# A change to a kernel

A Trainium2 kernel in raw Bass. Each change is traced through the code before it is run; then its result is given, and at the end why.

## The inputs

From the reference program:

~~~python
D_MODEL = 1024
BATCH = 1
SEQ = 256
DEPTH = 2
N_A = DEPTH // 2
N_B = DEPTH - N_A
H_A = 16
NOPE_A = 64
ROPE_A = 32
V_A = 64
Q_LORA = 768
KV_LORA = 256
WIDTH_A = H_A * V_A
QBLOCK = 128
H_B = 16
HD_B = 64
WIDTH_B = H_B * HD_B
MOBA_BLOCK = 256
MOBA_TOPK = 3
QCHUNK = 8
THETA = 10000.0
LN_EPS = 1e-5
RMS_EPS = 1e-6
ALPHA = (2 * DEPTH) ** 0.25
BETA = (8 * DEPTH) ** (-0.25)
DEPTH_2 = 1
EPS = 1e-6
GRID_W = 64
D_MIX = D_MODEL
GLA_HEADS = 4
GLA_DK = 64
GLA_DV = 128
GLA_KEY_WIDTH = GLA_HEADS * GLA_DK
GLA_WIDTH = GLA_HEADS * GLA_DV
GLA_GATE_RANK = 16
GLA_GATE_NORM = 16.0
GLA_CHUNK = 64
ATT_HEADS = 8
ATT_KV_HEADS = 2
ATT_HEAD_DIM = 64
ATT_WIDTH = ATT_HEADS * ATT_HEAD_DIM
ATT_KV_WIDTH = ATT_KV_HEADS * ATT_HEAD_DIM
Q_BLOCK = 128
ROPE_THETA = 10000.0
N_GROUPS = 8
EXPERTS_PER_GROUP = 8
N_EXPERTS = N_GROUPS * EXPERTS_PER_GROUP
TOP_K = 2
D_EXPERT = 512
MOE_BLOCK = 128
D_IN = 2336
_drawn_inputs = setup_inputs
def setup_inputs(seed=0):
    out = dict(first_inputs(seed))
    for name, value in second_inputs(seed + 1).items():
        if name != "x":
            out[name + "_2"] = value
    return out
def setup_inputs(seed=0):
    import zlib
    import numpy as np
    out = dict(_drawn_inputs(seed))
    spreads = {}
    factors = {'mla_q_norm': 8.0,
     'mla_kv_norm': 8.0,
     'gla_up_fwd_bias_2': 3.324,
     'gla_up_bwd_bias_2': 2.951,
     'gla_out_gain_2': 6.815,
     'q_norm_gain_2': 3.028,
     'k_norm_gain_2': 4.171,
     'att_out_gain_2': 3.177,
     'norm2_gain_2': 2.891,
     'b_group_2': 6.954,
     'b_expert_2': 8.0,
     'final_gain_2': 2.834}
    for name, (base, spread) in spreads.items():
        noise = np.random.default_rng([zlib.crc32(name.encode()), seed]).standard_normal(out[name].shape)
        drawn = base * np.exp(spread * noise) if base else spread * noise
        out[name] = __import__('jax').numpy.asarray(drawn.astype(out[name].dtype))
    for name, factor in factors.items():
        out[name] = (out[name] * factor).astype(out[name].dtype)
    return out
~~~

## The kernel

This version passes the check below. Parts that the changes do not touch are left out, as marked.

~~~python
from contextlib import ExitStack
import numpy as np
import concourse.bass as bass
from concourse import mybir
ALU = mybir.AluOpType
ACT = mybir.ActivationFunctionType
AX = mybir.AxisListType
F32 = mybir.dt.float32
F32R = mybir.dt.float32r
BF16 = mybir.dt.bfloat16
I32 = mybir.dt.int32
P = 128
D = 1024
SEQ = 256
TILES = SEQ // P
KD = D // P
# ... lines 17 to 32 left out
NE = NG * EPG
FE = 512
SLOTS = 32
GROUP = 4
ROUNDS = NE // GROUP
PASSES = SEQ // SLOTS
BIG = 1e30
RING = 6
FRONT = 4
FRONT_SLOT = (4, 0, 2, 3)
SLOT = 4096
LAG = 2
BLOCKS = (
# ... lines 46 to 69 left out
JOB = {job: n for n, job in enumerate(JOBS)}
def block_of(job):
    name, b, _ = job
    first = min(i for i, x in enumerate(BLOCKS) if x[0] == name)
    if (name, b) == ("moba_w_kv", 3):
        return first + 7
    return first if name == "mla_w_ukv" else first + b
LAST_JOB = [max(n for n, job in enumerate(JOBS) if block_of(job) == b) for b in range(len(BLOCKS))]
# ... lines 78 to 93 left out
for _n, (_name, _w) in enumerate((("mla", 4), ("ln0t0", 1), ("ln0t1", 1), ("ln1t0", 1), ("ln1t1", 1),
# ... lines 95 to 102 left out
def shape_constants():
# ... lines 104 to 121 left out
    src, dst = i[:, None], i[None, :]
# ... lines 123 to 125 left out
    out = {
# ... lines 127 to 136 left out
        "iota": np.tile(np.arange(1, SLOTS + 1), (P, 1)),
# ... lines 138 to 146 left out
def build(nc, t):
    where, const_cols = const_layout()
    with ExitStack() as ctx:
        def sb(name, shape, dt=F32):
            return ctx.enter_context(nc.sbuf_tensor(name, shape, dt))
        def sem(name):
            return ctx.enter_context(nc.semaphore(name))
        bank = [ctx.enter_context(nc.psum_tensor(f"bank{i}", [P, 512], F32)) for i in range(8)]
# ... lines 155 to 167 left out
        ring = sb("ring", [P, RING, SLOT])
        ring_lo = shared("ring_lo", [P, RING, SLOT], ring_at)
        consts = sb("consts", [P, const_cols])
        res = sb("res", [P, TILES, D])
# ... lines 172 to 174 left out
        expert_area = nc.alloc_sbuf_tensor_at("expert_area", [P, KD * SEQ], F32, offset=xt_at)
# ... lines 176 to 179 left out
        gate = within_spare("gate", [P, TILES, D], 0)
# ... lines 181 to 184 left out
        pair_probs_t = [within_spare(f"pair_probs_t{n}", [P, 512], at) for n, at in enumerate((3072, 3584, SLOT + 2752, SLOT + 3264))]
        latent_row = within_spare("latent_row", [P, D], 3072)
# ... lines 187 to 194 left out
        wide = sb("wide", [P, TILES, D])
        mixed_lo = shared("mixed_lo", [P, TILES, D], wide_at)
        val_at = aligned()
        val = sb("val", [P, TILES, D])
        stage_at = aligned()
        stage = sb("stage", [P, 4, 512])
        early_down = nc.alloc_sbuf_tensor_at("early_down", [P, SLOT], F32, offset=val_at)
# ... lines 202 to 208 left out
        values_hi = [shared(f"values_hi{n}", [P, SLOT // 2], at) for n, at in enumerate((qk_at, val_at))]
        stage_hi = [shared(f"stage_hi{n}", [P, SLOT // 2], at) for n, at in enumerate((qk_at + 4 * 6144, stage_at))]
        latents_hi = [shared(f"latents_hi{n}", [P, SLOT // 2], at) for n, at in enumerate((wide_at, spare_at + 8192))]
# ... lines 212 to 248 left out
        state_b = val[:, :, 512:1024].rearrange("p t (a e) -> p t a e", a=2)
        att_q = gate[:, :, 512:1024]
        key_rows = wide[:, :, 0:320]
        k_padded = gate[:, :, 512:1024]
        group_probs_t = [probs_t.rearrange("p a b -> p (a b)"), tmp[:, 0, 0:512]]
        up_w = probs[0:33, 2:4, :].rearrange("p a b -> p (a b)")
        masked = wide[:, :, 512:1024]
        masked_back = tmp[:, :, 0:512]
        final_row = tmp[:, 1, :]
        extra = qk.rearrange("p (m n) -> p m n", m=2)
        picked = expert_area[:, 0:1024].rearrange("p (c s) -> p c s", c=KD)
        weighted = expert_area[:, 1280:1536].rearrange("p (t s) -> p t s", t=2)
        back = expert_area[:, 1536:1792]
        picked_pairs = expert_area[:, 0:1024].rearrange("p (c s) -> p c s", c=2 * KD)
# ... lines 263 to 273 stand in the diff
        top1, best1, top1_negative, top2, best2, ratio = (small[:, a:a + 2] for a in (168, 170, 172, 174, 176, 178))
        share, share1, share2 = (small[:, a:a + 2] for a in (180, 182, 184))
        logits = small[:, 0:2 * (NG + NE)].rearrange("p (t n) -> p t n", t=TILES)
        routing = tmp[:, 0, :].rearrange("p (t n) -> p t n", t=TILES)
        g_work, g_low = routing[:, :, 0:NG], routing[:, :, NG:2 * NG]
        work1, hot1, second, work2, chosen, part2 = (routing[:, :, a:a + NE] for a in (16, 80, 144, 208, 272, 336))
        q_scale = small[:, 192:194]
        logit_bank = bank[6:8]
        ranks_in = [bank[6][:, P:P + NE], bank[2][:, 0:NE]]
        counts_in = bank[3][:, 0:NE]
        routed = wide.rearrange("p t (c k) -> p t c k", c=KD)
        last_weighted = tmp[:, 0, 0:4 * P].rearrange("p (e t s) -> p e t s", e=2, t=TILES)
        last_back = tmp[:, 0, 4 * P:8 * P]
        first_stream = tmp[:, 1, :].rearrange("p (c s) -> p c s", c=KD)
        last_out = [weighted.rearrange("p t s -> p (t s)"), onehot.rearrange("p t s -> p (t s)")]
        final_sum = [[bank[4], bank[5]], [bank[6], bank[7]]]
        final_gain = early_down[0:1, 0:D]
        idle_bank = bank[1]
        hidden_in = bank[2][:, 0:2 * P]
        hidden_pair_in = [hidden_in, bank[0][:, 0:2 * P]]
        first_set = ring[:, 0:4, :].rearrange("p (m k) n -> p m (k n)", m=2)
        weight_sets = [first_set, second_set]
        back_in, down_in = bank[3][:, 0:2 * P], bank[3][:, 2 * P:4 * P]
# ... lines 297 to 364 left out
        logits_in_psum = sem("logits_in_psum")
        mask_ready = sem("mask_ready")
        tops_ready = sem("tops_ready")
        gates_exp = sem("gates_exp")
        logits_taken = sem("logits_taken")
        rank_moved = sem("rank_moved")
        ranks_in_psum = sem("ranks_in_psum")
        total_in_psum = sem("total_in_psum")
        routing_ready = sem("routing_ready")
        first_gate_up_landed = [sem(f"first_gate_up_landed{i}") for i in range(GROUP)]
        first_down_landed = [sem(f"first_down_landed{i}") for i in range(GROUP)]
        first_part_used = sem("first_part_used")
        second_gate_up_landed = [sem(f"second_gate_up_landed{i}") for i in range(GROUP)]
# ... lines 378 to 383 stand in the diff
        back_in_psum = sem("back_in_psum")
        back_ready = sem("back_ready")
        hidden_in_psum = sem("hidden_in_psum")
        silu_done = sem("silu_done")
        hidden_ready = sem("hidden_ready")
        hidden_t_ready = sem("hidden_t_ready")
        down_in_psum = sem("down_in_psum")
        down_drained_act = sem("down_drained_act")
        down_drained_dve = sem("down_drained_dve")
        last_gate_up_landed = [sem(f"last_gate_up_landed{i}") for i in range(2)]
        last_down_landed = [sem(f"last_down_landed{i}") for i in range(3)]
        row_in_psum = sem("row_in_psum")
        row_ready = sem("row_ready")
# ... lines 397 to 419 left out
        ALL_SUMS = 4 * (ROUNDS * PASSES - 1)
# ... lines 421 to 463 left out
        def piece_of(b, piece):
            size = BLOCKS[b][1] // 2 * BLOCKS[b][3]
            k = 2 * SPLIT.index(b) + piece + 4
            if BLOCKS[b][0] == "mla_w_ukv":
                at = slice(1024 * piece, 1024 * piece + 1024)
                w, lo = (a[:, slot_of(b), :].rearrange("p (c n) -> p c n", c=2)[:, :, at] for a in (ring, ring_lo))
                return k, w, lo, hi_of(b, piece).rearrange("p (c n) -> p c n", c=2)
            at = slice(size * piece, size * (piece + 1))
            return k, ring[:, slot_of(b), at], ring_lo[:, slot_of(b), at], hi_of(b, piece)
        def quarter_of(i, b=0):
            at = slice(1024 * i, 1024 * i + 1024)
            return ring[:, slot_of(b), at], ring_lo[:, slot_of(b), at], ring_lo[:, (5, 1)[b], at]
# ... lines 476 to 492 left out
        def _(sp):
# ... lines 494 to 496 left out
            for i in range(4):
                if i < 3:
                    part = (slice(0, 256), slice(256, 512), slice(512, D))[i]
# ... lines 500 to 502 left out
            def load_small():
                for at, src in ((slice(0, Q_LORA), t["mla_q_norm"]), (slice(Q_LORA, D), t["mla_kv_norm"])):
# ... lines 505 to 528 left out
            for b, (name, kc, first, n) in enumerate(BLOCKS):
# ... lines 530 to 534 left out
                src = (w if name == "moba_w_kv" else w[0])[:, first:first + n].rearrange("(c p) n -> p c n", p=P)
                dst = ring[:, slot_of(b), 0:kc * n].rearrange("p (c n) -> p c n", c=kc)
# ... lines 537 to 542 left out
            def gate_or_up(name, e, dst, signal):
                src = t[name][0, bass.ds(e, 1)].rearrange("e (p c) f -> p (e c f)", c=KD)
                sp.dma_start(dst, src).then_inc(signal, 16)
            def down(e, dst, signal):
                src = t["w_down_2"][0, bass.ds(e, 1)].rearrange("e (p k) n -> p (e k n)", k=4)
                sp.dma_start(dst, src).then_inc(signal, 16)
            def load_expert(e, parity, gate_up_free, down_free):
                gate_up_free()
                for k, name in enumerate(("w_gate_2", "w_up_2")):
                    gate_or_up(name, e, ring[:, 2 * parity + k, :], gate_up_landed[parity])
                down_free()
                down(e, ring[:, 4 + parity, :], down_landed[parity])
            def load_pair(e, q, frees):
                for name, k, free in (("w_gate_2", 0, frees[0]), ("w_up_2", 1, frees[1])):
# ... lines 557 to 565 stand in the diff
                return lambda: sp.wait_ge(hidden_in_psum, count)
            def down_taken(count):
                return lambda: sp.wait_ge(down_in_psum, count)
            def load_further_experts(first, rounds, before=0):
                with sp.Fori(0, rounds) as r:
                    for i in range(GROUP):
                        taken = before + first + GROUP * r + (GROUP - 1 + i)
                        load_expert(GROUP * r + (first + GROUP + i), i % 2, hidden_taken(taken), down_taken(taken))
            def load_further_pairs(first, rounds):
                with sp.Fori(0, rounds) as r:
# ... lines 576 to 583 stand in the diff
                hidden_taken(e - 1)()
                for half in range(2):
                    at = slice(4 * half, 4 * half + 4)
                    for k, name in enumerate(("w_gate_2", "w_up_2")):
                        src = t[name][0, e].rearrange("(p c) f -> p c f", c=KD)
                        sp.dma_start(gate_up[:, k, at], src[:, at]).then_inc(last_gate_up_landed[half], 16)
                down_taken(e - 1)()
                src = t["w_down_2"][0, e].rearrange("(p k) n -> p (k n)", k=4)
                for n, ks in enumerate(LAST_DOWN):
                    at = slice(D * ks[0], D * (ks[-1] + 1))
                    sp.dma_start(ring[:, 5, at], src[:, at]).then_inc(last_down_landed[n], 16)
            def load_late_down(n):
                if n == 0:
                    sp.wait_ge(logits_in_psum, 1)
# ... lines 598 to 602 left out
                src = t["w_down_2"][0, 3].rearrange("(p k) n -> p k n", k=4)
                sp.dma_start(late_down[n], src[:, n, :]).then_inc(first_down_landed[3], 16)
            def load_first_experts():
                projected("w_in_2", 3)
                gate_or_up("w_gate_2", 0, ring[:, 0, :], first_gate_up_landed[0])
                projected("w_in_2", 4)
                down(0, ring[:, 2, :], first_down_landed[0])
                sp.wait_ge(decay_in_psum, 2)
                sp.wait_ge(gqa_ready, 2)
                gate_or_up("w_up_2", 3, spare[:, 1, :], first_gate_up_landed[3])
                sp.wait_ge(gla_intra, 2)
                down(2, early_down[:], first_down_landed[2])
                gate_or_up("w_up_2", 1, extra[:, 1, :], first_gate_up_landed[1])
                sp.wait_ge(scores_in_psum, UNIT0["g"] + UNITS_G)
                gate_or_up("w_gate_2", 1, extra[:, 0, :], first_gate_up_landed[1])
                sp.wait_ge(gla_gated, 2)
                sp.wait_ge(out_in_psum, OUT0["g"] + TILES)
                gate_or_up("w_gate_2", 3, spare[:, 0, :], first_gate_up_landed[3])
                projected("w_out_2", 0)
                down(1, ring[:, 5, :], first_down_landed[1])
                gate_or_up("w_gate_2", 2, ring[:, 3, :], first_gate_up_landed[2])
                load_late_down(0)
                projected("w_out_2", 1)
                gate_or_up("w_up_2", 0, ring[:, 1, :], first_gate_up_landed[0])
                gate_or_up("w_up_2", 2, ring[:, 4, :], first_gate_up_landed[2])
# ... lines 628 to 630 left out
            for part in range(4):
                if part < 3:
                    sp.wait_ge(first_part_used, part + 1)
                else:
                    hidden_taken(1)()
                at = slice(1024 * part, 1024 * part + 1024)
                for k, name in enumerate(("w_gate_2", "w_up_2")):
                    sp.dma_start(ring[:, k, at], t[name][0, 4].rearrange("(p c) f -> p (c f)", c=KD)[:, at]).then_inc(
# ... lines 639 to 641 left out
            down_taken(1)()
            down(5, ring[:, 2, :], second_down_landed[1])
            hidden_taken(2)()
            for k, name in enumerate(("w_gate_2", "w_up_2")):
                gate_or_up(name, 6, extra[:, k, :], second_gate_up_landed[2])
            down_taken(2)()
            down(4, ring[:, 5, :], second_down_landed[0])
            hidden_taken(3)()
            for k, name in enumerate(("w_gate_2", "w_up_2")):
                gate_or_up(name, 5, ring[:, 3 + k, :], second_gate_up_landed[1])
            down_taken(3)()
            down(6, early_down[:], second_down_landed[2])
            hidden_taken(4)()
            for k, name in enumerate(("w_gate_2", "w_up_2")):
                gate_or_up(name, 7, spare[:, k, :], second_gate_up_landed[3])
            down_taken(5)()
            down(7, ring[:, 5, :], second_down_landed[3])
# ... lines 659 to 670 stand in the diff
            most = sp.value_load(largest[0:1, 0:1], min_val=0, max_val=SEQ)
            with sp.If(most > SLOTS):
                with sp.Fori(1, PASSES) as p:
                    for e in range(GROUP):
                        load_expert(e, e % 2, hidden_taken(NE * p + (e - 1)), down_taken(NE * p + (e - 1)))
                    load_further_experts(0, ROUNDS - 1, NE * p)
            for n, (tile, at) in enumerate(((0, 0), (0, 512), (1, 512))):
                half = slice(at, at + 512)
                sp.wait_ge(out_ready, n + 1)
                sp.dma_start(t["out"][0, tile * P:(tile + 1) * P, half], wide[:, tile, half]).then_inc(out_stored, 16)
            sp.wait_ge(out_stored, 16 * 4)
        @block.gpsimd
        def _(pool):
# ... lines 684 to 707 left out
            def queries_in():
# ... lines 709 to 711 left out
                for n, (tile, way) in enumerate([(i, j) for i in range(TILES) for j in range(2)]):
# ... lines 713 to 733 left out
        def _(act):
# ... lines 735 to 774 left out
            def split_hi(b, piece, chunks=range(4)):
                k, w, _, hi = piece_of(b, piece)
                if piece == 0 and chunks[0] == 0:
# ... lines 778 to 783 left out
                else:
                    n, first_gain = BLOCKS[b][3], WEIGHT_GAIN[BLOCKS[b][0]] + 4 * piece
                    for c in chunks:
                        gain = gain_cols[:, first_gain + c:first_gain + c + 1]
                        last = nc.scalar.mul(hi[:, n * c:n * c + n], w[:, n * c:n * c + n], gain)
                if chunks[-1] == 3:
# ... lines 790 to 840 left out
            for n, job in enumerate([("mla_w_uq", b, tile) for b in range(4) for tile in range(TILES)]):
# ... lines 842 to 852 left out
            for n, job in enumerate([("mla_w_ukv", b, tile) for b in range(4) for tile in range(TILES)]):
# ... lines 854 to 882 left out
            def softmax_pairs(kind):
                for p in range(PAIRS):
                    if kind == "b" and 12 <= p < 14:
                        for chunks in (range(2), range(2, 4)):
                            split_hi(block_of(("w_in_2", 0, 0)), p - 12, chunks)
# ... lines 888 to 947 left out
            for n, (b, tile) in enumerate([(b, tile) for b in range(2) for tile in range(TILES)]):
# ... lines 949 to 973 left out
            for k, (w, b) in enumerate((("gla_up_fwd_2", "gla_up_fwd_bias_2"), ("gla_up_bwd_2", "gla_up_bwd_bias_2"))):
# ... lines 975 to 1045 left out
            for tile in range(TILES):
                act.wait_ge(proj_in_sbuf, JOB["w_out_2", 1, tile] + 1)
                squares(res[:, tile, :], 186 + tile, unused).then_inc(sumsq_done, 1)
# ... lines 1049 to 1059 left out
            def silu_gate(n, i, of=0):
                act.wait_ge(hidden_in_psum, GROUP * n + (i + 1))
                nc.scalar.activation(act_g_pair[of], hidden_pair_in[of][:, 0:P], ACT.Silu).then_inc(silu_done, 1)
            def drain_down(n, i):
                act.wait_ge(down_in_psum, GROUP * n + (i + 1))
                nc.scalar.copy(expert_out[SLOTS * i:SLOTS * i + SLOTS, 0:256], down_in[0:32, :])
                nc.scalar.copy(expert_out[SLOTS * i:SLOTS * i + SLOTS, 256:512],
                               down_in[32:64, :]).then_inc(down_drained_act, 1)
# ... lines 1068 to 1073 left out
            with act.Fori(2, ROUNDS - 1) as r:
                for q in range(2):
                    for parity in range(2):
                        silu_gate(r, 2 * q + parity, parity)
                    for parity in range(2):
                        drain_down(r, 2 * q + parity)
# ... lines 1080 to 1082 left out
            for i in range(GROUP):
                silu_gate(ROUNDS - 1, i)
                if i < 2:
                    drain_down(ROUNDS - 1, i)
                else:
                    act.wait_ge(down_in_psum, NE - GROUP + i + 1)
                    nc.scalar.copy(last_out[i - 2][0:64, :], down_in[0:64, :]).then_inc(down_drained_act, 1)
            with act.If(most > SLOTS):
                with act.Fori(1, PASSES) as p:
                    expert_rounds(ROUNDS, ROUNDS * p)
                act.wait_ge(sum_in_psum, ALL_SUMS)
            for tile in range(TILES):
# ... lines 1095 to 1097 left out
                for half in range(2):
                    k = 2 * tile + half
                    last = nc.scalar.activation(expert_area[:, 512 * k:512 * k + 512], final_sum[tile][half][:],
# ... lines 1101 to 1108 left out
        def _(dve):
# ... lines 1110 to 1146 left out
            def split_lo(b, pieces=(0, 1), chunks=range(4)):
                for piece in pieces:
# ... lines 1149 to 1151 left out
                    if BLOCKS[b][0] not in WEIGHT_GAIN:
                        if len(chunks) < 4:
                            at = slice(n * chunks[0], n * (chunks[-1] + 1))
                            w, lo, hi = w[:, at], lo[:, at], hi[:, at]
                        last = nc.vector.tensor_tensor(lo, w, hi.bitcast(F32), ALU.subtract)
                    else:
                        first_gain = WEIGHT_GAIN[BLOCKS[b][0]] + 4 * piece
                        for c in chunks:
# ... lines 1160 to 1163 left out
                    if chunks[-1] == 3:
                        last.then_inc(split_ready, 1)
            def mix_lo(tile):
                for half in range(2):
                    n = tr[0]
                    dve.wait_ge(x_hi_drained, 16 + 2 * tile + half + 1)
                    chunks = slice(4 * half, 4 * half + 4)
                    dst = mixed_lo[:, tile, 512 * half:512 * half + 512].rearrange("p (c s) -> p c s", s=P)
                    nc.vector.tensor_tensor(dst, tr_bank[n % 2][:].rearrange("p (c s) -> p c s", s=P),
                                            xt_hi[:, chunks, tile * P:tile * P + P].bitcast(F32),
# ... lines 1174 to 1218 left out
            for tile in range(TILES):
                if tile == 0:
                    dve.wait_ge(latent_row_landed, 32)
                for n, at in enumerate((slice(0, Q_LORA), slice(Q_LORA, D))):
# ... lines 1223 to 1342 left out
            def attention_pairs(kind, beside=(), first=0):
                for step in range(PAIRS + 2):
                    if first <= step < PAIRS:
# ... lines 1346 to 1385 left out
            attention_pairs("a", first=2)
            def ask_norm1(tile):
                rs, column = f"norm1t{tile}", 18 + tile
                dve.wait_ge(sumsq_done, 2 + tile + 1)
                ask(rs, nc.vector.tensor_scalar(variances(rs), small[:, column:column + 1], 1 / D, RMS_EPS,
# ... lines 1391 to 1414 left out
            def output_side(layer, name, first, second):
# ... lines 1416 to 1420 left out
                first()
# ... lines 1422 to 1533 left out
            for tile in range(TILES):
                at = slice(HD * tile, HD * tile + HD)
                for x, heads, first, k in ((att_q[:, tile, :], QH, 0, 0), (att_kv[:, tile, 0:128], KVH, QH, 2)):
                    x3 = x.rearrange("p (h d) -> p h d", h=heads)
                    link(nc.vector.tensor_tensor(x3, x3, r[:, 10 * tile + first:10 * tile + first + heads].rearrange(
# ... lines 1539 to 1545 left out
            for n, (tile, way) in enumerate([(i, j) for i in range(TILES) for j in range(2)]):
# ... lines 1547 to 1614 left out
            def first_out_lo(*chunks):
                return lambda: split_lo(first_out, (1,), chunks)
# ... lines 1617 to 1635 left out
            def ask_norm2(tile):
                dve.wait_ge(sumsq_done, 4 + tile + 1)
                ask(f"norm2t{tile}", nc.vector.tensor_scalar(variances(f"norm2t{tile}"), small[:, 186 + tile:187 + tile],
                                                             1 / D, RMS_EPS, ALU.mult, ALU.add))
# ... lines 1640 to 1676 left out
            def onehot_of(r, tile):
                nc.vector.tensor_tensor(
                    onehot[:, tile, :].rearrange("p (e s) -> p e s", e=GROUP),
                    const("iota").rearrange("p (e s) -> p e s", e=1).to_broadcast([P, GROUP, SLOTS]),
                    rank[:, tile, bass.ds(GROUP * r, GROUP)].rearrange("p (e s) -> p e s", s=1).to_broadcast(
                        [P, GROUP, SLOTS]), ALU.is_equal).then_inc(onehot_ready, 1)
# ... lines 1683 to 1702 left out
            def weights(r, n):
                dve.wait_ge(onehot_ready, 3 * n + 2)
                for tile in range(TILES):
                    last = nc.vector.tensor_tensor(
                        weighted[:, tile, :].rearrange("p (e s) -> p e s", e=GROUP),
                        onehot[:, tile, :].rearrange("p (e s) -> p e s", e=GROUP),
                        gates[:, tile, bass.ds(GROUP * r, GROUP)].rearrange("p (e s) -> p e s", s=1).to_broadcast(
                            [P, GROUP, SLOTS]), ALU.mult)
                last.then_inc(onehot_ready, 1)
            def take_picked(n):
                for half in range(2):
                    dve.wait_ge(picked_in_psum, 2 * n + (half + 1))
                    gains = pick_gain[:, 4 * half:4 * half + 4].rearrange("p (c a) -> p c a", a=1)
                    nc.vector.tensor_tensor(picked[:, 4 * half:4 * half + 4, :],
                                            bank[half][:].rearrange("p (c s) -> p c s", c=4),
                                            gains.to_broadcast([P, 4, P]), ALU.mult).then_inc(picked_ready, 1)
# ... lines 1719 to 1732 stand in the diff
                nc.vector.tensor_copy(expert_out[SLOTS * i:SLOTS * i + SLOTS, 768:1024],
                                      down_in[96:128, :]).then_inc(down_drained_dve, 1)
            def expert_round(r, n, following=True, taken=False):
                if not taken:
                    weights(r, n)
                    take_picked(n)
                if following:
                    dve.wait_ge(onehot_ready, 3 * n + 3)
                    onehots(r + 1)
                take_back(n)
                for i in range(GROUP):
                    hidden_of(GROUP * n + i)
                    drain_down(n, i)
            def take_picked_pairs(n):
                for half in range(2):
                    dve.wait_ge(picked_in_psum, 2 * n + (half + 1))
                    gains = pair_gain[:, 8 * half:8 * half + 8].rearrange("p (c a) -> p c a", a=1)
                    nc.vector.tensor_tensor(picked_pairs[:, 8 * half:8 * half + 8, :],
                                            bank[half][:].rearrange("p (c s) -> p c s", c=8),
                                            gains.to_broadcast([P, 8, 64]), ALU.mult).then_inc(picked_ready, 1)
            def paired_round(r):
                weights(r, r)
                take_picked_pairs(r)
                dve.wait_ge(onehot_ready, 3 * r + 3)
                onehots(r + 1)
# ... lines 1758 to 1764 stand in the diff
                weights(n, n)
                dve.wait_ge(onehot_ready, 3 * n + 3)
                for e in range(2):
                    slots = slice(P - SLOTS * (2 - e), P - SLOTS * (1 - e))
                    for tile in range(TILES):
                        last = nc.vector.tensor_copy(
                            last_weighted[:, e, tile, :].rearrange("p (j s) -> p j s", j=4),
                            weighted[:, tile, slots].rearrange("p (j s) -> p j s", j=1).to_broadcast([P, 4, SLOTS]))
                last.then_inc(last_weighted_ready, 1)
                take_picked(n)
                take_back(n)
                for i in range(GROUP):
                    hidden_of(GROUP * n + i)
# ... lines 1778 to 1784 left out
                    else:
                        dve.wait_ge(down_in_psum, GROUP * n + i + 1)
                        nc.vector.tensor_copy(last_out[i - 2][64:P, :], down_in[64:P, :]).then_inc(down_drained_dve, 1)
# ... lines 1788 to 1791 left out
            dve.wait_ge(gates_exp, 2)
            link(nc.vector.scalar_tensor_tensor(share, ratio, 1.0, g_sum, ALU.add, ALU.mult))
            link(nc.vector.reciprocal(share1, share))
            link(nc.vector.tensor_tensor(share2, share1, ratio, ALU.mult))
            for tile in range(TILES):
                at = slice(tile, tile + 1)
                last = nc.vector.tensor_scalar(part2[:, tile, :], work2[:, tile, :], best2[:, at], share2[:, at],
                                               ALU.is_equal, ALU.mult)
            link(last)
            for tile in range(TILES):
                last = nc.vector.scalar_tensor_tensor(gates[:, tile, :], hot1[:, tile, :], share1[:, tile:tile + 1],
                                                      part2[:, tile, :], ALU.mult, ALU.add)
            last.then_inc(gates_ready, 1)
            dve.wait_ge(gates_ready, 1)
# ... lines 1806 to 1811 stand in the diff
            most = dve.value_load(largest[0:1, 0:1], min_val=0, max_val=SEQ)
            last_round(ROUNDS - 1)
            with dve.If(most > SLOTS):
                dve.wait_ge(final_in_psum, TILES)
                with dve.Fori(1, PASSES) as p:
                    dve.wait_ge(onehot_ready, 3 * ROUNDS * p)
                    nc.vector.tensor_scalar(rank[:], rank[:], -float(SLOTS), None, ALU.add).then_inc(rank_moved, 1)
                    dve.wait_ge(rank_moved, p)
                    onehots(0)
                    with dve.Fori(0, ROUNDS - 1) as r:
                        expert_round(r, ROUNDS * p + r)
                    expert_round(ROUNDS - 1, ROUNDS * p + (ROUNDS - 1), False)
                dve.wait_ge(sum_in_psum, ALL_SUMS)
            def ask_final(tile):
# ... lines 1826 to 1829 left out
                ask(f"finalt{tile}", nc.vector.tensor_scalar(variances(f"finalt{tile}"), small[:, 148 + tile:149 + tile],
                                                             1 / D, RMS_EPS, ALU.mult, ALU.add))
# ... lines 1832 to 1850 left out
        def _(pe):
            tr = [0]
            def transposes(blocks):
# ... lines 1854 to 1856 left out
                for i, x in enumerate(blocks):
# ... lines 1858 to 1863 left out
            def project_piece(job, piece, chunks=range(4)):
# ... lines 1865 to 1875 left out
                if piece == 0 and chunks[0] == 0:
                    pe.wait_ge(proj_in_sbuf, n - 1)
                for c in chunks[:per]:
# ... lines 1879 to 1883 left out
                    for n, (x, w) in enumerate(((x_hi[at], hi), (x_hi[at], lo), (whole_lo, hi))):
                        last = nc.tensor.matmul(dst, x, w[:, c, :], start=(piece == 0 and c == 0 and n == 0),
                                                stop=(piece == 1 and c == per - 1 and n == 2))
                if piece == 1 and chunks[-1] == 3:
# ... lines 1888 to 1928 left out
            def attention_pairs(kind, score, values, beside, first=0):
# ... lines 1930 to 1944 left out
                for step in range(PAIRS + 3):
                    if first <= step < PAIRS:
# ... lines 1947 to 2131 left out
            for i, n in enumerate((0, 2, 1, 3)):
# ... lines 2133 to 2231 left out
            for tile in range(TILES):
                for h in range(GH):
                    pair, odd = h // 2, h % 2
                    rows = slice(GDK * odd, GDK * odd + GDK)
                    for j in range(2):
                        chunk = 2 * tile + j
                        ways = [(0, chunk - 1)] * (chunk > 0) + [(1, NCHUNK - 2 - chunk)] * (chunk < NCHUNK - 1)
                        for k, (way, step) in enumerate(ways):
# ... lines 2240 to 2262 left out
            def router(tile, chunks):
                xt_ready()
                turned = xt[:, :, 0:P] if tile else first_stream
                for c in chunks:
                    last = nc.tensor.matmul(logit_bank[tile][:, 0:NG + NE], turned[:, c, :], router_w[:, c, :],
# ... lines 2268 to 2338 left out
                pe.wait_ge(onehot_ready, 3 * n + 3)
                for tile in range(TILES):
                    last = nc.tensor.transpose(back_in[:, P * tile:P * tile + P], weighted[:, tile, :], ident)
                last.then_inc(back_in_psum, 1)
            def gate_and_up(i, gate_up, chunks, released=False):
                both = gate_up.rearrange("p m (c j q) -> p m c j q", c=KD, j=4)
                for c in chunks:
                    for j in range(4):
                        last = nc.tensor.matmul(hidden_in[SLOTS * j:SLOTS * j + SLOTS, :],
                                                picked[:, c, SLOTS * i:SLOTS * i + SLOTS],
                                                both[:, :, c, j, :], start=(c == 0), stop=(c == KD - 1))
                    if c == KD - 1:
                        last.then_inc(hidden_in_psum, 1)
                    elif released and c % 2:
# ... lines 2353 to 2367 stand in the diff
            def gate_up_of(n, i):
                if n == 0:
                    return (ring[:, 0:2, :], extra, ring[:, 3:5, :], spare)[i]
                if n == 1 and i >= 2:
                    return (extra, spare)[i - 2]
                if n == 1:
                    return ring[:, 3 * (i % 2):3 * (i % 2) + 2, :]
                return ring[:, 2 * (i % 2):2 * (i % 2) + 2, :]
            def down_of(n, i):
                if n == 0:
                    return (ring[:, 2, :], ring[:, 5, :], early_down, late_down)[i]
                if n == 1:
                    return (ring[:, 5, :], ring[:, 2, :], early_down, ring[:, 5, :])[i]
                return ring[:, 4 + i % 2, :]
            def expert(n, i, fixed=None, unsignalled=0):
                x = GROUP * n + i
                gate_up, down_w = gate_up_of(fixed, i), down_of(fixed, i)
# ... lines 2385 to 2387 left out
                    pe.wait_ge(second_gate_up_landed[i], 32 if i else 128)
                else:
                    pe.wait_ge(gate_up_landed[i % 2], 64 * (n - (ROUNDS - 1)) + (32 * (ROUNDS - 3) + 32 * (i // 2) + 32
                                                                           - 32 * unsignalled * (i % 2)))
                if i == 0:
                    for half in range(2):
                        pe.wait_ge(picked_ready, 2 * n + half + 1)
                        gate_and_up(i, gate_up, range(4 * half, 4 * half + 4), fixed == 0)
                    turn_weights(n)
                else:
                    gate_and_up(i, gate_up, range(KD))
                hidden_turned(x)
                if fixed == 0:
                    pe.wait_ge(first_down_landed[i], 64 if i == 3 else 16)
# ... lines 2402 to 2408 stand in the diff
            def sum_round(n):
                pe.wait_ge(back_ready, n + 1)
                down_drained(GROUP * n + GROUP)
                for k in range(4):
                    tile, half = k // 2, k % 2
                    nc.tensor.matmul(final_sum[tile][half][:], back[:, P * tile:P * tile + P],
                                     expert_out[:, 512 * half:512 * half + 512], start=False, stop=False,
                                     skip_group_check=True).then_inc(sum_in_psum, 1)
            def pick_pairs(n):
                pe.wait_ge(onehot_ready, 3 * n + 2)
                rows = routed.rearrange("p t c (k h) -> p t c k h", h=2)
                slots = onehot.rearrange("p t (q e s) -> p t q e s", q=2, e=2)
                for c in range(2 * KD):
                    for tile in range(TILES):
                        for parity in range(2):
                            last = nc.tensor.matmul(
                                bank[c // 8][64 * parity:64 * parity + 64, 64 * (c % 8):64 * (c % 8) + 64],
                                rows[:, tile, c % 8, :, c // 8], slots[:, tile, :, parity, :], start=(tile == 0),
# ... lines 2427 to 2429 left out
            def pair_gate_up(q):
                both = weight_sets[q].rearrange("p m (c j n) -> p m c j n", c=2 * KD, j=4)
                for c in range(2 * KD):
                    for parity in range(2):
                        rows = slice(64 * parity, 64 * parity + 64)
                        for j in range(4):
                            last = nc.tensor.matmul(hidden_pair_in[parity][SLOTS * j:SLOTS * j + SLOTS, :],
                                                    picked_pairs[rows, c, SLOTS * q:SLOTS * q + SLOTS],
                                                    both[rows, :, c, j, :], start=(c == 0), stop=(c == 2 * KD - 1))
                        if c == 2 * KD - 1:
                            last.then_inc(hidden_in_psum, 1)
            def paired_round(n):
                pick_pairs(n)
                for q in range(2):
                    pe.wait_ge(gate_up_landed[q], 32 * (n - 2) + 32)
                    if q == 0:
                        pe.wait_ge(picked_ready, 2 * n + 2)
                    nc.tensor.matmul(bank[2][0:SLOTS, 4 * P - SLOTS:4 * P], ident[:, 0:SLOTS], ident[:, 0:SLOTS],
                                     start=True, stop=True)
                    pair_gate_up(q)
                    if q == 0:
                        turn_weights(n)
# ... lines 2452 to 2461 stand in the diff
                    pick_first(1)
                else:
                    pick_tokens(n)
                for i in range(GROUP):
                    expert(n, i, fixed, unsignalled)
                sum_round(n)
            def spread_row(half):
                nc.tensor.matmul(idle_bank[:], const("ones")[0:1, :], final_gain[:, 512 * half:512 * half + 512],
                                 start=True, stop=True).then_inc(row_in_psum, 1)
            def stay_awake(n):
                pairs = consts[:, 0:2 * P].bitcast(BF16)
                for _ in range(n):
                    nc.tensor.matmul(idle_bank[:], pairs[:, 0:P], pairs, start=True, stop=True)
            def last_round(n):
# ... lines 2476 to 2488 left out
                rows = slice(0, SLOTS * 2)
# ... lines 2490 to 2497 left out
                def packed_sums(e):
                    pe.wait_ge(last_back_ready, 1)
                    down_drained(GROUP * n + e + 3)
                    for turn in range(2):
                        pe.wait_ge(final_begun, 2 * e + turn + 1)
                        for tile, j in ((0, turn), (0, 2 + turn), (1, 1 - turn), (1, 3 - turn)):
                            rows = slice(SLOTS * j, SLOTS * j + SLOTS)
# ... lines 2505 to 2515 left out
                for half in range(2):
                    pe.wait_ge(last_gate_up_landed[half], 32)
                    gate_and_up(i, ring[:, 2:4, :], range(4 * half, 4 * half + 4))
# ... lines 2519 to 2521 left out
                for landed_down, ks in zip(last_down_landed, LAST_DOWN):
                    pe.wait_ge(landed_down, 16)
                    down(ring[:, 5, :], ks)
# ... lines 2525 to 2529 left out
            with pe.Fori(2, ROUNDS - 1) as r:
                paired_round(r)
            last_round(ROUNDS - 1)
            with pe.If(most > SLOTS):
                with pe.Fori(1, PASSES) as p:
                    with pe.Fori(0, ROUNDS) as r:
                        expert_round(ROUNDS * p + r, unsignalled=1)
# ... lines 2537 to 2548 left out
~~~

## The check

Each version is built for the chip and then run in the instruction-level simulator with its race detector on. The run must end, and the outputs must be finite and agree with the reference within bounds. A version can fail by a data race, a semaphore race, a deadlock, NaN or inf, wrong values, a read of memory that it has not written, or a refusal by the build. The simulator fills memory that was never written with NaN and refuses most reads of bytes that still belong to an earlier tile.

## Change 1, to the kernel above

~~~diff
--- before.py
+++ after.py
@@ -263,11 +263,12 @@
         act_g = expert_area[:, 1792:1920]
         hidden = expert_area[:, 1920:2048]
         act_g_pair = [act_g, expert_area[:, 1024:1152]]
-        hidden_pair = [hidden, expert_area[:, 1152:1280]]
+        hidden_zeros = early_down[:, 2048:2560].rearrange("p (w n) -> p w n", w=2)
+        hidden_pair_t = early_down[:, 2560:3072].rearrange("p (w n) -> p w n", w=2)
+        down_pair = ring[:, 4:6, :].rearrange("p k n -> p (k n)")
         unused = consts[:, where["cum_fwd"][0]:where["iota"][0]]
         expert_out = unused[:, 0:1024]
         hidden_t = unused[:, 1024:1152]
-        hidden_t_pair = [hidden_t, unused[:, 1408:1536]]
         onehot = unused[:, 1152:1408].rearrange("p (t s) -> p t s", t=2)
         g_exp = small[:, 200:216].rearrange("p (t n) -> p t n", t=TILES)
         g_top, g_best, g_negative, g_sum = (small[:, a:a + 2] for a in (160, 162, 164, 166))
@@ -378,6 +379,7 @@
         second_down_landed = [sem(f"second_down_landed{i}") for i in range(GROUP)]
         gate_up_landed = [sem(f"gate_up_landed{i}") for i in range(2)]
         down_landed = [sem(f"down_landed{i}") for i in range(2)]
+        down_pair_landed = sem("down_pair_landed")
         onehot_ready = sem("onehot_ready")
         picked_in_psum = sem("picked_in_psum")
         picked_ready = sem("picked_ready")
@@ -557,9 +559,10 @@
                     free()
                     src = t[name][0, bass.ds(e, 2)].rearrange("e (p c) f -> (e p) (c f)", c=2 * KD)
                     sp.dma_start(weight_sets[q][:, k, :], src).then_inc(gate_up_landed[q], 16)
+                frees[2]()
                 for parity in range(2):
-                    frees[2 + parity]()
-                    down(e + parity, ring[:, 4 + parity, :], down_landed[parity])
+                    src = t["w_down_2"][0, bass.ds(e + parity, 1)].rearrange("e (f k) n -> f (e k n)", k=2 * 4)
+                    sp.dma_start(down_pair[parity::2, :], src).then_inc(down_landed[parity], 16)
             def projected(name, b):
                 sp.wait_ge(proj_in_psum, JOB[name, b, TILES - 1] + 1)
             def hidden_taken(count):
@@ -576,8 +579,7 @@
                     for q in range(2):
                         e = GROUP * r + (first + 2 * q)
                         used = hidden_taken(GROUP * r + (first + 2 * q - 2))
-                        load_pair(e, q, (used, used, down_taken(GROUP * r + (first + 2 * q - 1)),
-                                         down_taken(GROUP * r + (first + 2 * q))))
+                        load_pair(e, q, (used, used, down_taken(e)))
             def load_last_expert():
                 e = NE - 1
                 gate_up = ring[:, 2:4, :].rearrange("p m (c f) -> p m c f", c=KD)
@@ -659,12 +661,17 @@
             def fifth_used():
                 hidden_taken(6)()
                 down_taken(6)()
-            load_pair(8, 0, (hidden_taken(5), fifth_used, hidden_taken(6), down_taken(8)))
-            load_pair(10, 1, (hidden_taken(8), hidden_taken(7), down_taken(9), down_taken(10)))
+            load_pair(8, 0, (hidden_taken(5), fifth_used, down_taken(8)))
+            load_pair(10, 1, (hidden_taken(8), hidden_taken(7), down_taken(10)))
             load_further_pairs(3 * GROUP, ROUNDS - 4)
             e = NE - GROUP
-            load_expert(e, 0, hidden_taken(e - 2), down_taken(e - 1))
-            load_expert(e + 1, 1, hidden_taken(e - 2), down_taken(e))
+            hidden_taken(e - 2)()
+            for i in range(2):
+                for k, name in enumerate(("w_gate_2", "w_up_2")):
+                    gate_or_up(name, e + i, ring[:, 2 * i + k, :], gate_up_landed[i])
+            down_taken(e)()
+            for i in range(2):
+                down(e + i, ring[:, 4 + i, :], down_landed[i])
             load_expert(e + 2, 0, hidden_taken(e + 1), down_taken(e + 1))
             load_last_expert()
             sp.wait_ge(routing_ready, 1)
@@ -1719,14 +1726,21 @@
             def take_back(n):
                 dve.wait_ge(back_in_psum, n + 1)
                 nc.vector.tensor_copy(back, back_in).then_inc(back_ready, 1)
-            def hidden_of(x, of=0):
+            def hidden_of_pair(x, of):
                 dve.wait_ge(silu_done, x + 1)
-                gate_up = [a.rearrange("p (q k) -> p k q", k=4)
+                gate_up = [a.rearrange("p (q k) -> p k q", k=8)
                            for a in (act_g_pair[of], hidden_pair_in[of][:, P:2 * P])]
-                nc.vector.tensor_tensor(hidden_pair[of].rearrange("p (k q) -> p k q", k=4), *gate_up,
-                                        ALU.mult).then_inc(hidden_ready, 1)
+                own = hidden_zeros[:, of, :].rearrange("p (k q e) -> p k q e", k=8, e=2)[:, :, :, of]
+                nc.vector.tensor_tensor(own, *gate_up, ALU.mult).then_inc(hidden_ready, 1)
                 dve.wait_ge(hidden_ready, x + 1)
-                nc.vector.transpose(hidden_t_pair[of], hidden_pair[of]).then_inc(hidden_t_ready, 1)
+                nc.vector.transpose(hidden_pair_t[:, of, :], hidden_zeros[:, of, :]).then_inc(hidden_t_ready, 1)
+            def hidden_of(x):
+                dve.wait_ge(silu_done, x + 1)
+                gate_up = [a.rearrange("p (q k) -> p k q", k=4) for a in (act_g, hidden_in[:, P:2 * P])]
+                nc.vector.tensor_tensor(hidden.rearrange("p (k q) -> p k q", k=4), *gate_up, ALU.mult).then_inc(
+                    hidden_ready, 1)
+                dve.wait_ge(hidden_ready, x + 1)
+                nc.vector.transpose(hidden_t, hidden).then_inc(hidden_t_ready, 1)
             def drain_down(n, i):
                 dve.wait_ge(down_in_psum, GROUP * n + i + 1)
                 nc.vector.tensor_copy(expert_out[SLOTS * i:SLOTS * i + SLOTS, 512:768], down_in[64:96, :])
@@ -1758,7 +1772,7 @@
                 take_back(r)
                 for q in range(2):
                     for parity in range(2):
-                        hidden_of(GROUP * r + (2 * q + parity), parity)
+                        hidden_of_pair(GROUP * r + (2 * q + parity), parity)
                     for parity in range(2):
                         drain_down(r, 2 * q + parity)
             def last_round(n):
@@ -1806,6 +1820,7 @@
             weights(0, 0)
             expert_round(0, 0, taken=True)
             expert_round(1, 1)
+            nc.vector.memset(hidden_zeros, 0.0)
             with dve.Fori(2, ROUNDS - 1) as r:
                 paired_round(r)
             dve.wait_ge(routing_ready, 1)
@@ -2353,15 +2368,23 @@
                         last.then_inc(first_part_used, 1)
             def hidden_turned(x):
                 pe.wait_ge(hidden_t_ready, x + 1)
-            def down(down_w, chunks, turned=hidden_t):
+            def down(down_w, chunks):
                 w = down_w if isinstance(down_w, list) else [down_w[:, D * k:D * k + D] for k in range(4)]
                 for k in chunks:
                     for j in range(4):
                         last = nc.tensor.matmul(down_in[SLOTS * j:SLOTS * j + SLOTS, :],
-                                                turned[:, SLOTS * k:SLOTS * k + SLOTS],
+                                                hidden_t[:, SLOTS * k:SLOTS * k + SLOTS],
                                                 w[k][:, 256 * j:256 * j + 256], start=(k == 0), stop=(k == 3))
                 if k == 3:
                     last.then_inc(down_in_psum, 1)
+            def down_of_pair(parity):
+                for k in range(8):
+                    for j in range(4):
+                        last = nc.tensor.matmul(down_in[SLOTS * j:SLOTS * j + SLOTS, :],
+                                                hidden_pair_t[:, parity, SLOTS * k:SLOTS * k + SLOTS],
+                                                down_pair[:, D * k + 256 * j:D * k + 256 * j + 256],
+                                                start=(k == 0), stop=(k == 7))
+                last.then_inc(down_in_psum, 1)
             def down_drained(x):
                 pe.wait_ge(down_drained_act, x)
                 pe.wait_ge(down_drained_dve, x)
@@ -2402,7 +2425,8 @@
                 elif fixed == 1:
                     pe.wait_ge(second_down_landed[i], 16)
                 else:
-                    pe.wait_ge(down_landed[i % 2], 32 * (n - 2) + (16 * (i // 2) + 16 - 16 * unsignalled * (i % 2)))
+                    pe.wait_ge(down_landed[i % 2], 32 * (n - (ROUNDS - 1)) + (16 * (i // 2) + 16
+                                                                         - 16 * unsignalled * (i % 2)))
                 if i:
                     down_drained(x)
                 down(down_w, range(4))
@@ -2452,10 +2476,11 @@
                     for parity in range(2):
                         i = 2 * q + parity
                         hidden_turned(GROUP * n + i)
-                        pe.wait_ge(down_landed[parity], 32 * (n - 2) + (16 * q + 16))
+                        if parity == 0:
+                            pe.wait_ge(down_pair_landed, 32 * (n - 2) + (16 * q + 16))
                         if i:
                             down_drained(GROUP * n + i)
-                        down(ring[:, 4 + parity, :], range(4), hidden_t_pair[parity])
+                        down_of_pair(parity)
                 sum_round(n)
             def expert_round(n, fixed=None, unsignalled=0):
                 if fixed == 0:
~~~

### Trace

1. The diff, in order.
 - Aliases: `hidden_zeros` = early_down columns 2048:2560, `hidden_pair_t` = early_down 2560:3072, `down_pair` = ring slots 4 and 5 as [128, 8192]. `hidden_pair` and `hidden_t_pair` go.
 - Semaphore: `down_pair_landed` is declared.
 - `load_pair`: one free, then two DMAs into `down_pair[parity::2, :]`, each with `.then_inc(down_landed[parity], 16)`.
 - `load_further_pairs` and the calls for experts 8 and 10 pass three frees. The loads of experts e and e+1 (e = NE-GROUP = 60) are reordered.
 - DVE: `hidden_of_pair` is new and `hidden_of` loses `of`. A memset of `hidden_zeros` is added before the Fori.
 - PE: `down_of_pair` has eight chunks. `expert` waits on `down_landed` with base `n - (ROUNDS - 1)`. The paired round waits on `down_pair_landed`.

2. Layout of the paired down projection. Partition 32j+s of the silu product holds slot s, features 128j to 128j+127. Splitting those as `(q k)` with k=8 gives feature 128j+8q+k. `own` places it at column 32k+2q+of. The 32x32 block transpose puts it at partition 32j+2q+of, columns 32k+s. The source `(f k)` with k=8 puts feature F on row f=F//8=16j+q, column block k, and `parity::2` sends row f to partition 2f+parity=32j+2q+parity. The two agree. The other parity's partitions meet zeros in `hidden_pair_t`, so contraction over 128 partitions gives one expert. 8 blocks x 64 features = 512 = FE.

3. Shapes. The source of each DMA is [64, 8*1024]; `down_pair[parity::2, :]` is [64, 8192]. A step of two rows in dim 0 is a DMA operand here, not a compute operand. PE and DVE operands still step one row: `down_pair[:, ...]`, `hidden_pair_t[:, parity, ...]`. Output `down_in[32j:32j+32]` is 256 columns within bank 3. Nothing here is outside the operand rules.

4. Could the memset hit early_down while it still holds the down weights of expert 6? DVE runs it after `expert_round(1, 1)`, whose last `drain_down(1, 3)` waits `down_in_psum` >= 4+3+1 = 8. PE matmuls complete in program order, so expert 6's reads (count 7) are over. PE had waited `second_down_landed[2]` before reading, so that DMA had landed too. The row `final_gain` takes columns 0:1024, clear of 2048:3072. Closed by the wait for 8.

5. Does the transpose see the zeros and the products? `dve.wait_ge(hidden_ready, x + 1)` follows the product's increment on the same in-order engine, and the memset is earlier on that engine. For reuse of `hidden_pair_t[:, 0]` at expert 10 (x=10): `drain_down(2, 1)` waited `down_in_psum` >= 10 before it, so PE had finished experts 8 and 9. The overwrite is ordered.

6. Are ring slots 4 and 5 free when the first pair's down weights arrive? `frees[2]` = `down_taken(8)`. Slot 4 was gate/up for expert 5 (`ring[:, 3:5, :]`), read before count 6 of hidden. Slot 5 was the down weight of expert 7 (`down(7, ring[:, 5, :], ...)`), read before count 8 of down. Both precede. For experts 10 and 11 it is `down_taken(10)`, after 8 and 9 have read both slots. In the loop, r=0, q=0: e=12 and `down_taken(12)`, after experts 10 and 11. That ordering holds.

7. Who increments `down_pair_landed`? PE in round 2, q=0, parity 0 executes `pe.wait_ge(down_pair_landed, 32 * (n - 2) + (16 * q + 16))`, target 0+0+16 = 16. The new name appears in the diff twice: the declaration and this wait. The only DMAs writing `down_pair` are those in `load_pair`, and they signal `.then_inc(down_landed[parity], 16)`. The semaphore was introduced by this change, so unchanged left-out lines cannot name it. The value stays 0 while the target is 16.

8. Is that wait reached? PE enters `pe.Fori(2, ROUNDS - 1)` unconditionally. With NE=64, GROUP=4, ROUNDS is 16, so rounds 2 to 14 run. `pick_pairs(2)`, the gate_up wait for 32 (two DMAs of 16 for q=0) and `pair_gate_up(0)` can proceed. `hidden_turned(8)` is met by `hidden_of_pair(8, 0)`. Then PE stops at `down_pair_landed` >= 16.

9. What depends on it? `down_in_psum` stays at 8. ACT's drain and DVE's `drain_down(2, 0)` wait for 9. SP in `load_pair(10, 1, ...)` waits `down_taken(10)`. `out_ready` never arrives, and SP's closing `out_stored` wait cannot be met. Nothing breaks the stop.

10. Remaining places. The last round's `expert` waits `down_landed[i % 2]` >= 32*(15-15)+16 = 16 for i=0. Pair loads would have raised this semaphore to 16 from the first pair on, so that wait would pass without the last experts' weights, a hazard of a race. The counts confirm that both sides assume pair loads signal elsewhere. PE never reaches that round. The target grows by 16 per q, so it also assumes one increment of 16 per pair, while two DMAs are issued.

11. The gate/up loads of experts 60 and 61 wait `hidden_taken(58)`, as before; down weights wait `down_taken(60)`, covering both slots. The definition of `second_set` is among the left-out lines, so its overlap with early_down cannot be formed; its loads for expert 10 are gated by hidden counts 8 and 7.

12. Weighing. The layout, memset and buffer reuse hold. The certain fault on every schedule is the wait on `down_pair_landed`, which has no increment, met in round 2. The satisfied-too-early `down_landed` wait lies in round 15, behind it. The forecast is a hang: PE stuck at the first paired down projection.

Verdict before the run: it deadlocks (chance of passing: 2 in 100).

### Result

The version deadlocked.

~~~text
DeadlockException: Deadlock detected!
simulate(): machine quiescent with 50 timeline(s) still parked — deadlock:
  core 0 I-1181: parked on SemWait { wait: SyncWait { sync_type: semaphore, id: 215, ant_name: Some("down_in_psum"), wait_mode: sem_ge_reg, wait_value: None, wait_reg: Some("Activation_tmp_1172") }, receive_overhead_ns: 8 }
  core 0 I-242: parked on SemWait { wait: SyncWait { sync_type: semaphore, id: 215, ant_name: Some("down_in_psum"), wait_mode: sem_ge_imm, wait_value: Some(10), wait_reg: None }, receive_overhead_ns: 0 }
  core 0 I-2491: parked on SemWait { wait: SyncWait { sync_type: semaphore, id: 215, ant_name: Some("down_in_psum"), wait_mode: sem_ge_reg, wait_value: None, wait_reg: Some("DVE_tmp_2478") }, receive_overhead_ns: 7 }
  core 0 I-500: parked on SemWait { wait: SyncWait { sync_type: semaphore, id: 134, ant_name: Some("rsqrt_asked"), wait_mode: sem_ge_imm, wait_value: Some(14), wait_reg: None }, receive_overhead_ns: 35 }
[cut]
~~~

## Trying a fix

Step 7 found it; `down_in_psum` >= 10 (I-242) is SP's `down_taken(10)`, and the cut list hides PE. `load_pair` must signal `down_pair_landed`: 32 per pair, 64 per round. Beyond the trace, expert 61's `gate_up_landed[1]` increments must follow PE's wait for pair 58, hence `hidden_taken(59)`.

~~~diff
--- before.py
+++ after.py
@@ -563,5 +563,5 @@
                 for parity in range(2):
                     src = t["w_down_2"][0, bass.ds(e + parity, 1)].rearrange("e (f k) n -> f (e k n)", k=2 * 4)
-                    sp.dma_start(down_pair[parity::2, :], src).then_inc(down_landed[parity], 16)
+                    sp.dma_start(down_pair[parity::2, :], src).then_inc(down_pair_landed, 16)
             def projected(name, b):
                 sp.wait_ge(proj_in_psum, JOB[name, b, TILES - 1] + 1)
@@ -666,6 +666,6 @@
             load_further_pairs(3 * GROUP, ROUNDS - 4)
             e = NE - GROUP
-            hidden_taken(e - 2)()
             for i in range(2):
+                hidden_taken(e - 2 + i)()
                 for k, name in enumerate(("w_gate_2", "w_up_2")):
                     gate_or_up(name, e + i, ring[:, 2 * i + k, :], gate_up_landed[i])
@@ -2478,5 +2478,5 @@
                         hidden_turned(GROUP * n + i)
                         if parity == 0:
-                            pe.wait_ge(down_pair_landed, 32 * (n - 2) + (16 * q + 16))
+                            pe.wait_ge(down_pair_landed, 64 * (n - 2) + (32 * q + 32))
                         if i:
                             down_drained(GROUP * n + i)
~~~

Both DMAs of a pair now count, and the next pair's follow `down_taken`, hence PE's wait. `down_landed` starts at 0 for expert 60, so its target of 16 is right. The added wait for 59 needs only pair 58's gate and up weights, already issued, so it closes no cycle. Risks are the [128, 256] transpose, the memset's ordering and the left-out `second_set`; they look smaller than the fault that is closed. Chance of passing: 84 in 100.

The patched version passed the check.

The pass confirms the feed of `down_pair_landed` and its totals, 64 * 13 = 832 by the end of round 14. The patched version was not run on a chip. The patch cures the fault and keeps the pairing. It gives up only the head start of expert 61's gate and up loads before count 59. That hunk was not tested alone, so it is unproven, though the code calls for it. `second_set` stays unread.

## Why change 1 failed

A wait for a value above 0 whose semaphore has no increment never passes; the rule comes from the code. Before the change each paired wait was on the `down_landed[parity]` that its own DMA raised. Expert 61's gate and up loads stood behind `down_taken(59)` in SP order. A chip would hang too: the Trainium skill's page on debugging hangs lists unsatisfiable semaphore waits as a cause. The chip case is not run.

The trace in hindsight. The forecast was right; step 7 decided it by listing the uses of `down_pair_landed`, and step 9 holds.

Step 11 is false in "wait `hidden_taken(58)`, as before". Expert 61's loads formerly also stood behind `down_taken(e - 1)`, 59, in SP order, hence after PE had passed its `gate_up_landed[1]` wait of 416 for experts 58 and 59. Without it their increments were ordered neither after that wait nor after the increments it counted, and could help meet it early. The patched version restores the order with `hidden_taken(e - 2 + i)()`, 59 for expert 61. No run shows this fault alone.

Step 10's second fault is real in the failing version, also not run: target 16 against 416 already counted. The patched version does not have it, because the pair loads no longer raise `down_landed`. `second_set` rested on left-out lines.

To carry over. When a change adds a semaphore or moves DMA loads, match each wait to the `then_inc` that feeds it and total the increments up to the last round. For each removed wait, list the later loads that it also held back in queue order, including those that share a semaphore with an earlier load.
